# A change to a kernel

A Trainium2 kernel in raw Bass. Each change is traced through the code before it is run; then its result is given, and at the end why.

## The inputs

From the reference program:

~~~python
D_MODEL = 1024
BATCH = 1
SEQ = 1024
DEPTH = 2
DEC_BATCH = 8
DEC_SEQ = 4
PAST_LEN = 256
PAGE_SIZE = 128
N_MIXERS = 2
N_CONV_LAYERS = (DEPTH + 1) // 2
N_ATTN_LAYERS = DEPTH // 2
N_HEADS = 16
HEAD_DIM = D_MODEL // N_HEADS
CONV_WIDTH = 3
D_FF = 2816
Q_BLOCK = 128
NORM_EPS = 1e-6
SB_BIAS_MEAN = -6.0
kernel_name = "hybrid_shortconv_stickbreaking_convffn_step"
_drawn_inputs = setup_inputs
def setup_inputs(seed: int = 0) -> dict:
    key = jax.random.key(seed)
    ks = jax.random.split(key, 24)
    n_pages = PAST_LEN // PAGE_SIZE
    n_used = DEC_BATCH * n_pages
    n_pool = (5 * n_used + 3) // 4
    nrm = jax.random.normal
    f32 = jnp.float32
    d, w = D_MODEL, CONV_WIDTH
    perm = jax.random.permutation(ks[0], n_pool)[:n_used]
    page_table = perm.reshape(DEC_BATCH, n_pages).astype(jnp.int32)
    return {
        "x_prompt": nrm(ks[1], (BATCH, SEQ, d), f32),
        "x_sample": nrm(ks[2], (DEC_BATCH, DEC_SEQ, d), f32),
        "cache_k": nrm(ks[3], (N_ATTN_LAYERS, n_pool, PAGE_SIZE, N_HEADS, HEAD_DIM), f32),
        "cache_v": nrm(ks[4], (N_ATTN_LAYERS, n_pool, PAGE_SIZE, N_HEADS, HEAD_DIM), f32),
        "state_conv": nrm(ks[5], (N_CONV_LAYERS, DEC_BATCH, w - 1, d), f32),
        "state_ffn": nrm(ks[6], (DEPTH, DEC_BATCH, w - 1, D_FF), f32),
        "page_table": page_table,
        "norm_mix": 1.0 + 0.02 * nrm(ks[7], (DEPTH, d), f32),
        "norm_ffn": 1.0 + 0.02 * nrm(ks[8], (DEPTH, d), f32),
        "norm_final": 1.0 + 0.02 * nrm(ks[9], (d,), f32),
        "w_sc_in": nrm(ks[10], (N_CONV_LAYERS, d, 3 * d), f32) * d ** -0.5,
        "w_sc_dw": nrm(ks[11], (N_CONV_LAYERS, w, d), f32) * w ** -0.5,
        "w_sc_out": nrm(ks[12], (N_CONV_LAYERS, d, d), f32) * d ** -0.5,
        "w_qkv": nrm(ks[13], (N_ATTN_LAYERS, d, 3 * d), f32) * d ** -0.5,
        "w_o": nrm(ks[14], (N_ATTN_LAYERS, d, d), f32) * d ** -0.5,
        "sb_bias": SB_BIAS_MEAN + 0.5 * nrm(ks[19], (N_ATTN_LAYERS, N_HEADS), f32),
        "w_ffn_up": nrm(ks[15], (DEPTH, d, 2 * D_FF), f32) * d ** -0.5,
        "w_ffn_dw": nrm(ks[16], (DEPTH, w, D_FF), f32) * w ** -0.5,
        "b_ffn_dw": 0.01 * nrm(ks[17], (DEPTH, D_FF), f32),
        "w_ffn_down": nrm(ks[18], (DEPTH, D_FF, d), f32) * D_FF ** -0.5,
    }
def setup_inputs(seed=0):
    import zlib
    import numpy as np
    out = dict(_drawn_inputs(seed))
    spreads = {}
    factors = {'norm_final': 8.123,
     'sb_bias': 29.728,
     'b_ffn_dw': 8.0,
     'cache_k': 8.0,
     'cache_v': 8.0,
     'w_o': 8.0}
    for name, (base, spread) in spreads.items():
        noise = np.random.default_rng([zlib.crc32(name.encode()), seed]).standard_normal(out[name].shape)
        drawn = base * np.exp(spread * noise) if base else spread * noise
        out[name] = __import__('jax').numpy.asarray(drawn.astype(out[name].dtype))
    for name, factor in factors.items():
        out[name] = (out[name] * factor).astype(out[name].dtype)
    return out
~~~

## The kernel

This version passes the check below. Parts that the changes do not touch are left out, as marked.

~~~python
import concourse.bass as bass
from concourse import mybir
from contextlib import ExitStack
P = 128
D = 1024
KC = D // P
SEQ = 1024
NB, NT = 8, 4
NS = NB * NT
T = SEQ + NS
TJ = 3
TW = T // TJ
# ... lines 13 to 24 left out
T_QKV = T_FFN0 + N_FFN
# ... lines 26 to 28 left out
RAW, SPLIT = 2, 3
UNROLL = RAW * SPLIT
# ... lines 31 to 33 left out
TRIP_FILLS = 4 + KC
FULL = {}
FREE = {}
def _count():
    full, free = [0, 0], [0, 0]
    def phase(name, full0, full1, free0=None, free1=None):
        FULL[name] = tuple(full)
        FREE[name] = tuple(free)
        full[0] += full0
        full[1] += full1
        free[0] += full0 if free0 is None else free0
        free[1] += full1 if free1 is None else free1
# ... lines 46 to 48 left out
    phase("wo", KC // 2 - 1, KC // 2, KC // 2, KC // 2)
    phase("ffn1", (FFN_OUT - KC) // 2, (FFN_OUT - KC) // 2)
    phase("end", 0, 0)
_count()
M_SC, M_FFN = 0, (KC, KC + FC)
BLOCKS = TJ * KC
# ... lines 55 to 61 stand in the diff
B_SC_IN, B_SC_OUT, B_FFN0, B_WO, B_FFN1 = 0, TJ, 2 * TJ, 2 * TJ + BLOCKS, 3 * TJ + BLOCKS
TAKEN_FFN0, TAKEN_FFN1 = 0, BLOCKS
RING, QUAD_BANK, MEAN_BANK = 6, 6, 7
# ... lines 65 to 80 stand in the diff
WIDTH = [P * (i + 1) for i in TILE]
WIDE = [i >= 4 for i in TILE]
N_WIDE = sum(WIDE)
CHUNKS = 3 * TJ
PER_HEAD = 2 * STEPS
PER_TURN = 2 * (STEPS + N_WIDE)
PER_SECOND = 2 * N_WIDE
PER_VALUES = STEPS + N_WIDE
# ... lines 89 to 94 stand in the diff
    return 2 * (s + sum(WIDE[:s])) + 2 * u + h + 1
def values_done(s, u):
    if s < 0:
        return values_done(s + STEPS, u) - PER_VALUES
    return s + 1 + sum(WIDE[:s + u])
def second_done(s):
    return 2 * sum(WIDE[:s + 1])
def pair_count(pair, more=None):
    if more is None:
# ... lines 104 to 107 left out
def build(nc, x_in, weights, taps_sc, taps_ffn, state_sc, state_ffn, gains, bias_heads, bias_rows,
# ... lines 109 to 114 left out
    with ctx:
# ... lines 116 to 118 left out
        ctx.enter_context(nc.sbuf_tensor("arena", [P, arena // 4], f32))
# ... lines 120 to 134 left out
        h_hi = sb("h_hi", [P, KC, T], f32r)
        h_lo = sb("h_lo", [P, KC, T], f32r)
# ... lines 137 to 158 left out
        rstd = sb("rstd", [P, T])
# ... lines 160 to 166 left out
        total = sb("total", [P, T])
# ... lines 168 to 172 left out
        a_hi = sb("a_hi", [P, 2, 2, T], f32r)
        a_lo = sb("a_lo", [P, 2, 2, T], f32r)
# ... lines 175 to 202 left out
        bank = [ctx.enter_context(nc.psum_tensor(f"bank{n}", [P, 3 if n < 2 else 2, 512], f32)) for n in range(3)]
        out = [bank[0], bank[1]]
        spare = bank[2]
        def result(s):
            return out[s][:, :, 0:TW]
        score = [out[1][:, 0:2, :].rearrange("p a b -> p (a b)"), spare[:, :, :].rearrange("p a b -> p (a b)")]
        def wide(t):
            return t.rearrange("p (a b) -> p a b", a=TJ)
        def projected(n):
            return bank[n // 3][:, n % 3, 0:TW]
        def tokens(j):
# ... lines 214 to 219 stand in the diff
        def page_v(n, g):
            c = 4 * (n % 2) + 2 * g
            return pages_at[n // 2][:, c:c + 2, 512:1024]
        def square_of(nth, c):
            n = c % SQUARE_RING
            return (square + (c_gate if nth else y))[n // TJ][:, tokens(n % TJ)]
        def sem(name):
            return ctx.enter_context(nc.semaphore(name))
        raw_loaded = [sem(f"raw_loaded{n}") for n in range(RAW)]
        w_high = sem("w_high")
        w_split = sem("w_split")
# ... lines 231 to 236 left out
        taken = [sem("taken0"), sem("taken1")]
# ... lines 238 to 249 left out
        quads = sem("quads")
        quad_copied = sem("quad_copied")
        block_full = sem("block_full")
# ... lines 253 to 261 left out
        lin_taken = sem("lin_taken")
# ... lines 263 to 269 left out
        rstd_made = sem("rstd_made")
# ... lines 271 to 273 left out
        squared = sem("squared")
        summed = sem("summed")
# ... lines 276 to 282 left out
        a_ready = sem("a_ready")
# ... lines 284 to 290 left out
        turn_done = sem("turn_done")
        first_copied = sem("first_copied")
# ... lines 293 to 311 left out
        block = ctx.enter_context(nc.Block())
# ... lines 313 to 427 left out
        def _(pe):
            def three(o, w, c0, hi, lo, first, last, counts=False):
                mm = nc.tensor.matmul(o, w_hi[w][:, c0:c0 + P], hi, start=first, stop=False)
                if counts:
                    mm.then_inc(w_used, 1)
                nc.tensor.matmul(o, w_hi[w][:, c0:c0 + P], lo, start=False, stop=False)
                return nc.tensor.matmul(o, w_lo[w][:, c0:c0 + P], hi, start=False, stop=last)
            def mean_of(nth, j, n):
                pe.wait_ge(summed, summed_by(nth, j))
                nc.tensor.matmul(projected(n), mean[:, :], total[:, tokens(j)], start=True, stop=True).then_inc(mean_full, 1)
# ... lines 438 to 440 left out
            def last_mean(nth):
                pe.wait_ge(root_made, TJ * nth + 1)
                mean_of(nth, 2, 6)
            def linear(tile, ring, s, fill, midway=None):
                pe.wait_ge(w_split, tile + (RAW + 1))
                pe.wait_ge(taken[s], fill + 1)
                for k in range(KC):
                    for j in range(TJ):
                        mm = three(out[s][:, j, 0:TW], ring, k * P, h_hi[:, k, tokens(j)],
                                   h_lo[:, k, tokens(j)], k == 0, k == KC - 1, k == j == 0)
                    if midway is not None:
                        midway(k)
                mm.then_inc(full[s], 1)
            def first_linear(tile, s, fill, h_base):
                pe.wait_ge(w_split, tile + (RAW + 1))
                pe.wait_ge(taken[s], fill + 1)
                for j in range(TJ):
                    for k in range(KC):
                        pe.wait_ge(h_ready, h_base + j * KC + k + 1)
                        mm = three(out[s][:, j, 0:TW], tile % SPLIT, k * P, h_hi[:, k, tokens(j)],
                                   h_lo[:, k, tokens(j)], k == 0, k == KC - 1, k == j == 0)
                mm.then_inc(full[s], 1)
            def opening_tile():
                pe.wait_ge(taken[1], FREE["sc_in"][1] + 1)
                for j in range(TJ):
                    for k in range(KC + 1):
                        o = out[1][:, j, 0:TW]
                        if k < KC:
# ... lines 469 to 471 left out
                            mm = nc.tensor.matmul(o, w_hi[0][:, k * P:k * P + P], h_hi[:, k, tokens(j)], start=k == 0, stop=False)
                            if j == k == 0:
                                mm.then_inc(w_used, 1)
                        if k:
                            c0 = (k - 1) * P
                            pe.wait_ge(h_ready, j * KC + k)
                            nc.tensor.matmul(o, w_hi[0][:, c0:c0 + P], h_lo[:, k - 1, tokens(j)], start=False, stop=False)
                            if j == 0 and k == 1:
                                pe.wait_ge(first_half, 1)
                            if j == 0 and k == KC // 2 + 1:
                                pe.wait_ge(w_split, RAW + 1)
                            mm = nc.tensor.matmul(o, w_lo[0][:, c0:c0 + P], h_hi[:, k - 1, tokens(j)], start=False, stop=k == KC)
                mm.then_inc(full[1], 1)
            def second_tile():
                pe.wait_ge(second_high, 1)
                pe.wait_ge(taken[0], FREE["sc_in"][0] + 1)
                for j in range(TJ):
                    mm = nc.tensor.matmul(out[0][:, j, 0:TW], w_hi[1][:, 0:P], h_hi[:, 0, tokens(j)], start=True, stop=False)
                    if j == 0:
                        mm.then_inc(w_used, 1)
                    nc.tensor.matmul(out[0][:, j, 0:TW], w_hi[1][:, 0:P], h_lo[:, 0, tokens(j)], start=False, stop=False)
                pe.wait_ge(second_low, 1)
                for j in range(TJ):
                    nc.tensor.matmul(out[0][:, j, 0:TW], w_lo[1][:, 0:P], h_hi[:, 0, tokens(j)], start=False, stop=False)
                for k in range(1, KC):
# ... lines 497 to 504 stand in the diff
                pe.wait_ge(taken[s], fill + 1)
                for j in range(TJ):
                    for k in range(KC):
                        mm = three(out[s][:, j, 0:TW], tile % SPLIT, k * P, h_hi[:, k, tokens(j)],
                                   h_lo[:, k, tokens(j)], k == 0, k == KC - 1, k == j == 0)
                    mm.then_inc(block_full, 1)
            def tiles_of(name, tile0, h_base):
                for k in range(KC):
                    s = (k + 1) % 2
                    fill = FREE[name][s] + k // 2
                    if k == 0:
                        first_linear(tile0, s, fill, h_base)
                    elif k == KC - 1:
                        last_linear(tile0 + k, s, fill)
                    else:
                        linear(tile0 + k, (tile0 + k) % SPLIT, s, fill)
            def up(tile, ring0, k0, name, trip, h_base=None, norm=None):
                for n in range(4):
                    s = (k0 + n + 1) % 2
                    fill = trip * TRIP_FILLS + (FREE[name][s] + (k0 + n) // 2)
                    if n == 0 and h_base is not None:
                        first_linear(tile, s, fill, h_base)
                        means(norm)
                    else:
                        linear(tile + n, (ring0 + n) % SPLIT, s, fill,
                               (lambda k: k == 2 and last_mean(norm)) if n == 1 and norm is not None else None)
            def down(tile, ring0, k0, name, trip, slot, group, early_release):
                order = [(f, kk) for f in range(KC) for kk in range(2)]
# ... lines 533 to 535 left out
                for f, kk in order:
                    s = (k0 + f + 1) % 2
                    if f == 0:
                        pe.wait_ge(w_split, tile + (RAW + 1 + kk))
                        pe.wait_ge(a_ready, group * 2 + (3 + kk))
                    if kk == 0:
                        pe.wait_ge(taken[s], trip * TRIP_FILLS + (FREE[name][s] + (k0 + f) // 2 + 1))
                    for j in range(TJ):
                        mm = three(out[s][:, j, 0:TW], (ring0 + kk) % SPLIT, f * P,
                                   a_hi[:, slot, kk, j * TW:(j + 1) * TW],
                                   a_lo[:, slot, kk, j * TW:(j + 1) * TW], kk == 0, kk == 1,
                                   j == 0 and (f, kk) in (order[0], release))
# ... lines 548 to 582 stand in the diff
                name = f"ffn{layer}"
                t0 = (T_FFN0, T_FFN1)[layer]
                g0 = layer * PAIRS
                up(t0, t0, 0, name, 0, (H_FFN0, H_FFN1)[layer], (1, 3)[layer])
                for i in range(FFN_TRIPS):
# ... lines 588 to 596 left out
            for n in range(WARM):
                nc.tensor.matmul(projected(MEAN_BANK)[:, 0:P], mean[:, :], mean[:, :], start=True, stop=True)
            pe.wait_ge(made, 3)
            def sc_in(trip):
                for n in range(6):
                    s = (n + 1) % 2
                    tile, fill = trip * 6 + n, trip * 3 + (FREE["sc_in"][s] + n // 2)
                    if tile == 0:
                        opening_tile()
                    elif tile == 1:
                        second_tile()
# ... lines 608 to 614 stand in the diff
            ffn(0)
            def scores(count, s, par):
                i, width = TILE[s], WIDTH[s]
                pe.wait_ge(keep_done, count(PER_HEAD, 2 * s + 2))
                for n0 in range(0, width, 512):
                    n1 = min(n0 + 512, width)
# ... lines 621 to 627 left out
            def project(count, n, bank_n, chunks=range(KC), h_base=None):
                w, j = n // TJ, n % TJ
                ring = (T_QKV + w) % SPLIT
                for k in chunks:
                    if k == 0 and j == 0:
# ... lines 633 to 640 stand in the diff
                for h in range(2):
                    if u == 0:
                        pe.wait_ge(weighed, count(PER_HEAD, 2 * s + h + 2))
                    if u == 1:
                        pe.wait_ge(first_copied, count(PER_HEAD, 2 * s + h + 1 + FIRST_0))
                    elif s == 0:
                        pe.wait_ge(v_ready, count(2, 2))
                    elif WIDE[s - 1]:
                        pe.wait_ge(second_copied, count(PER_SECOND, second_done(s - 1) - 1 + h))
# ... lines 650 to 656 stand in the diff
                pe.wait_ge(lin_taken, count(CHUNKS, CHUNKS))
                pe.wait_ge(first_copied, count(PER_HEAD, FIRST_0))
                for b in range(QT):
                    mm = nc.tensor.transpose(turned[b // 4][:, b % 4 * P:(b % 4 + 1) * P],
                                             v_t[:, b * P:(b + 1) * P], ident[:, :])
                mm.then_inc(v_turned, 1)
            def values(count, s, u, new_values=False):
                i = TILE[s]
                if u == 0:
                    pe.wait_ge(first_copied, count(PER_HEAD, 2 * s + 2 + FIRST_0))
# ... lines 667 to 675 left out
                for b in blocks(s, u):
                    for h in range(2):
                        cols = slice(DH * h, DH * h + DH)
                        mm = nc.tensor.matmul(attended[cols, i % 4 * P:(i % 4 + 1) * P], v_rows[:, b, cols],
                                              w[h][:, b - 4 * u, :], start=b == 0, stop=b == i)
                mm.then_inc(pv_done, 1)
            def attend(count, after, par):
                for s in range(STEPS):
                    if s + 1 < STEPS:
                        scores(count, s + 1, par)
                    else:
                        pe.wait_ge(lin_taken, after(CHUNKS, 2 * TJ))
                        scores(after, 0, 1 - par)
                    if s == 0:
                        turn_v(count)
                    elif WIDE[s - 1]:
                        values(count, s - 1, 1)
                    ahead = {0: 6, STEPS - 1: KC}.get(s, 0)
                    if ahead:
                        pe.wait_ge(lin_taken, after(CHUNKS, s))
# ... lines 696 to 703 stand in the diff
                        project(after, s, 0, range(ahead, KC))
                    values(count, s, 0)
                    if WIDE[s]:
                        turn(count, s, 1)
            first = pair_count(0)
            for n in range(CHUNKS):
                if n < RING:
                    pe.wait_ge(block_taken, TAKEN_FFN0 + BLOCKS - RING + n + 1)
                else:
                    pe.wait_ge(lin_taken, n - TJ + 1)
# ... lines 714 to 720 stand in the diff
                    pe.wait_ge(lin_taken, 2 * TJ)
                    scores(first, 0, 0)
            for pair in range(KC - 1):
                attend(pair_count(pair), pair_count(pair + 1), pair % 2)
            def turn_new():
                pe.wait_ge(v_copied, KC)
                pe.wait_ge(att_out, 2 * (KC - 1) + OUT_0)
                for c in range(KC):
                    to = (sample_bank, attended)[c // 4]
                    mm = nc.tensor.transpose(to[0:NS, c % 4 * P:(c % 4 + 1) * P], v_s[:, c, :], ident[:, :])
                mm.then_inc(s_vturned, 1)
# ... lines 732 to 760 left out
            def sample_values(bp):
# ... lines 762 to 768 left out
                for page in range(PAGES):
                    for r in range(0, P, 32):
                        b, g = r // 64, r // 32 % 2
                        mm = nc.tensor.matmul(sample_bank[r:r + 32, :], w_ts[:, page, r:r + 32],
                                              page_v(2 * (bp % 2) + b, page)[:, g, :], start=False,
                                              stop=page == PAGES - 1, skip_group_check=True)
                mm.then_inc(s_full, 1)
            def sample_out(bp):
                pe.wait_ge(s_o_rows, bp + 1)
                for cc in range(KC // 2):
                    mm = nc.tensor.transpose(sample_bank[:, cc * P:(cc + 1) * P], o_rows[:, cc * P:(cc + 1) * P], ident[:, :])
                mm.then_inc(s_o_turned, 1)
# ... lines 781 to 806 left out
            sum_four(4, QUADS - 1)
            fold_mean(4, 2)
        @block.scalar
        def _(act):
            def act_op(o, i, func=ACT.Copy, **kw):
                return nc.scalar.activation(o, i, func, **kw)
# ... lines 813 to 816 left out
            def high(nth, f, j):
                act_op(h_hi[:, f, tokens(j)], x[:, f, tokens(j)], scale=gain[:, nth, f:f + 1]).then_inc(h_high, 1)
            def square_block(nth, f, j, nth_square):
                if nth_square >= 2:
                    act.wait_ge(summed, SUM_BASE[nth] + nth_square - 1)
# ... lines 822 to 831 stand in the diff
            def root(nth, j, n):
                act.wait_ge(mean_full, TJ * nth + j + 1)
                act_op(total[:, tokens(j)], projected(n), ACT.Sqrt, bias=eps[:, 0:1]).then_inc(root_made, 1)
            def roots(nth):
                for j in range(TJ):
                    root(nth, j, 6 + j % 2)
            def copy_gate(m):
                n, k = m % 2, 3 * m
                s = (k + 1) % 2
                act.wait_ge(convolved, m + 1)
                act.wait_ge(full[s], FULL["sc_in"][s] + k // 2 + 1)
                act_op(wide(c_gate[n][:, :]), result(s)).then_inc(taken[s], 1)
            def first_norm():
                act.preload_act_table(ACT.Sqrt)
                for j in range(TJ):
                    for f in range(KC):
                        act.wait_ge(x_loaded[f] if j == 0 else x_rest[j - 1][2 * f // KC], 16)
                        high(0, f, j)
                    if j == 1:
# ... lines 851 to 870 stand in the diff
                    s = (f + 1) % 2
                    act.wait_ge(taken[s], FREE[name][s] + f // 2 + 2)
                    if f >= 2:
                        act.wait_ge(summed, SUM_BASE[nth] + f - 1)
                    act_op(square[f % 2][:, :], x[:, f, :], ACT.Square).then_inc(squared, 1)
                for j in range(TJ):
                    act.wait_ge(block_full, base + j + 1)
# ... lines 878 to 883 left out
            def norm_of_ffn():
                act.preload_act_table(ACT.Sqrt)
                for c in range(BLOCKS):
                    act.wait_ge(block_taken, TAKEN_FFN0 + c + 1)
                    high(2, c % KC, c // KC)
                    square_in_ring(2, c)
                    if c in COPY_AT:
                        copy_sums(2, COPY_AT.index(c))
                    if c == ROOT_AT:
                        root(2, 0, MEAN_BANK)
                root(2, 1, MEAN_BANK)
                copy_sums(2, 2)
                root(2, 2, MEAN_BANK)
            def final_norm():
                act.preload_act_table(ACT.Sqrt)
                for c in range(BLOCKS):
# ... lines 900 to 902 left out
                    if f >= Y_BY_DVE[j]:
                        act_op(y_rows[:, f, tokens(j)], x[:, f, tokens(j)], scale=gain[:, 4, f:f + 1]).then_inc(y_gained, 1)
# ... lines 905 to 910 left out
            def split_mixed(ready, begun=0):
                for j in range(TJ):
                    for f in range(begun if j == 0 else 0, KC):
                        ready(f, j)
                        act_op(h_hi[:, f, tokens(j)], mixed[:, f, tokens(j)]).then_inc(h_high, 1)
            def split_early(chunks):
                act.wait_ge(s_scored, NB // 2)
                for f in chunks:
                    act_op(h_hi[:, f, tokens(0)], mixed[:, f, tokens(0)]).then_inc(h_high, 1)
            def samples(m, par, states, kept):
                tokens = ext[par][:, CW - 1 + SEQ:CW - 1 + T].rearrange("p (b t) -> p b t", t=NT)
                act_op(smp[par][:, :, CW - 1:], tokens).then_inc(smp_full, 1)
                act_op(smp[par][:, :, 0:CW - 1], states).then_inc(smp_full, 1)
                act_op(kept[:, 0:CW - 1], ext[par][:, SEQ:SEQ + CW - 1]).then_inc(smp_full, 1)
                act_op(kept[:, CW - 1:].rearrange("p (b t) -> p b t", t=CW - 1),
                       tokens[:, :, NT - CW + 1:]).then_inc(smp_full, 1)
            def ffn_chunk(m, par, chunk, layer, k, trip, slot, group):
                name = f"ffn{layer}"
                s = (k + 1) % 2
                act.wait_ge(taken[s], trip * TRIP_FILLS + (FREE[name][s] + k // 2 + 2))
# ... lines 931 to 960 left out
            act_op(bias_h[:, 1, :], bias_h[:, 0, :], scale=-1.0).then_inc(negated, 1)
            act_op(bias_r[:, 1:2], bias_r[:, 0:1], scale=-1.0).then_inc(negated, 1)
            for m in range(KC):
# ... lines 964 to 967 left out
                act.wait_ge(taken[s], FREE["sc_in"][s] + k // 2 + 2)
# ... lines 969 to 971 left out
            def mixed_ready(f, j):
                if f == 0:
                    act.wait_ge(block_full, B_SC_IN + j + 1)
# ... lines 975 to 977 left out
            act.wait_ge(taken[s], FREE["sc_in"][s] + (3 * (KC - 2) + 2) // 2 + 2)
# ... lines 979 to 986 left out
            def new_tokens(count, dst, src, copied):
                act_op(dst[:, ds(count(1, 0), 1), :].rearrange("p o t -> p (o t)"), src[:, SEQ:T]).then_inc(copied, 1)
            def bias_of(count, par):
                act_op(bias_pair[par][:, :, :], bias_h[:, :, ds(count(2, 0), 2)]).then_inc(pair_bias_set, 1)
                act.wait_ge(pair_bias_set, count(1, 1))
            def store_k(count, par):
                act.wait_ge(lin_taken, count(CHUNKS, TJ))
# ... lines 994 to 996 left out
            def keep_q(count, par):
                act.wait_ge(lin_taken, count(CHUNKS, 2 * TJ))
                new_tokens(count, q_s, q_t[par], q_copied)
            def store_v(count):
                act.wait_ge(lin_taken, count(CHUNKS, CHUNKS))
# ... lines 1002 to 1004 left out
            def sigmoids(count, s, par):
                for h in range(2):
# ... lines 1007 to 1009 left out
                    act.wait_ge(turn_done, count(PER_TURN, turns(before, int(WIDE[before]), h) + TURN_0))
                    act_op(beta[s % 2][h][:, 0:width], score[h][:, 0:width], ACT.Sigmoid,
                           bias=bias_pair[par][:, 0, h:h + 1]).then_inc(beta_done, 1)
                    act.wait_ge(scanned, count(PER_HEAD, 2 * s + h + 1))
                    act_op(keep[h][:, 0:width], score[h][:, 0:width], ACT.Sigmoid, scale=-1.0,
                           bias=bias_pair[par][:, 1, h:h + 1]).then_inc(keep_done, 1)
            def copy_first(count, s):
# ... lines 1017 to 1025 stand in the diff
                for h in range(2):
                    act.wait_ge(turn_done, count(PER_TURN, turns(s, 1, h) + TURN_0))
                    act_op(w_second[h][:, 0:n, :].rearrange("p a b -> p (a b)"),
                           turned[h][:, 0:n * P]).then_inc(second_copied, 1)
            def take_attended(count, s, u, half):
                act.wait_ge(pv_done, count(PER_VALUES, values_done(s, u) + VALUES_0))
                act_op(mixed[:, ds(count(1, 0), 1), 512 * half:512 * half + 512].rearrange("p o t -> p (o t)"),
                       attended).then_inc(att_out, 1)
            def attend(count, after, par):
                for s in range(STEPS):
# ... lines 1036 to 1039 left out
                    if s + 1 < STEPS:
                        sigmoids(count, s + 1, par)
                    elif after is not None:
                        bias_of(after, 1 - par)
                        sigmoids(after, 0, 1 - par)
# ... lines 1045 to 1047 left out
                    if s == 4 and after is not None:
                        store_k(after, 1 - par)
                    if s == STEPS - 1:
# ... lines 1051 to 1065 left out
            def copy_new():
                act.wait_ge(s_vturned, 1)
                for n, bank_n in enumerate((sample_bank, attended)):
                    act_op(v_new[:, 512 * n:512 * n + 512], bank_n[0:NS, :]).then_inc(s_vnew, 1)
            def sample_sigmoids(bp):
# ... lines 1071 to 1074 left out
                act_op(beta_s[:, :], z, ACT.Sigmoid, bias=bias_r[:, 0:1]).then_inc(s_beta, 1)
                act_op(keep_s[:, :], z, ACT.Sigmoid, scale=-1.0, bias=bias_r[:, 1:2]).then_inc(s_keep, 1)
            def sample_copy(bp):
# ... lines 1078 to 1081 left out
                act_op(w_ts[0:NS, PAGES, :], sample_bank[0:NS, PAST:PAST + P]).then_inc(s_wt, 1)
            def sample_rows(bp):
# ... lines 1084 to 1086 left out
                act_op(o_rows[:, :], sample_bank).then_inc(s_o_rows, 1)
# ... lines 1088 to 1130 left out
        def _(dve):
            V = nc.vector
            for s in range(2):
                dve.sem_inc(taken[s], 1)
# ... lines 1135 to 1139 left out
            dve.sem_inc(turn_done, TURN_0)
            dve.sem_inc(pv_done, VALUES_0)
            dve.sem_inc(first_copied, FIRST_0)
            dve.sem_inc(att_out, OUT_0)
            dve.sem_inc(a_ready, 2)
# ... lines 1145 to 1150 left out
            def low(nth, f, j):
                dve.wait_ge(h_high, H_BASE[nth] + KC * j + f + 1)
                V.scalar_tensor_tensor(h_lo[:, f, tokens(j)], x[:, f, tokens(j)], gain[:, nth, f:f + 1],
                                       h_hi[:, f, tokens(j)].bitcast(f32), ALU.mult, ALU.subtract).then_inc(h_ready, 1)
            def sum_block(nth, f, j, nth_sum):
                dve.wait_ge(squared, SQ_BASE[nth] + nth_sum + 1)
                if f == 0:
                    V.tensor_copy(total[:, tokens(j)], square[0][:, tokens(j)]).then_inc(summed, 1)
                else:
                    dve.wait_ge(summed, SUM_BASE[nth] + nth_sum)
                    V.tensor_tensor(total[:, tokens(j)], total[:, tokens(j)], square[f % 2][:, tokens(j)],
                                    ALU.add).then_inc(summed, 1)
            def invert(nth, j):
                dve.wait_ge(root_made, TJ * nth + j + 1)
                V.reciprocal(rstd[:, tokens(j)], total[:, tokens(j)]).then_inc(rstd_made, 1)
            def invert_all(nth):
                for j in range(TJ):
                    invert(nth, j)
                dve.wait_ge(rstd_made, TJ * (nth + 1))
            H_BASE = {0: H_SC_IN, 1: H_FFN0, 2: H_QKV, 3: H_FFN1}
            def first_norm():
                for j in range(TJ):
                    for f in range(KC):
# ... lines 1174 to 1190 stand in the diff
                    n = SUM_BASE[nth] + f
                    dve.wait_ge(squared, SQ_BASE[nth] + f + 1)
                    if f == 0:
                        V.tensor_copy(total[:, :], square[0][:, :]).then_inc(summed, 1)
                    else:
                        dve.wait_ge(summed, n)
                        V.tensor_tensor(total[:, :], total[:, :], square[f % 2][:, :], ALU.add).then_inc(summed, 1)
                f, added = KC - 1, TJ * (nth // 2)
                s = (f + 1) % 2
                for j in range(TJ):
                    dve.wait_ge(block_full, base + j + 1)
                    V.tensor_tensor(x[:, f, tokens(j)], x[:, f, tokens(j)], out[s][:, j, 0:TW], ALU.add).then_inc(x_added, 1)
# ... lines 1203 to 1207 left out
                dve.sem_inc(taken[s], 1)
                invert_all(nth)
            def add_block(base, c):
                j, f = c // KC, c % KC
                dve.wait_ge(block_full, base + c + 1)
                V.tensor_tensor(x[:, f, tokens(j)], x[:, f, tokens(j)], projected(RING_BANK[c % RING]), ALU.add).then_inc(block_taken, 1)
            def norm_of_ffn():
                for c in range(BLOCKS + 1):
# ... lines 1216 to 1219 left out
            def final_norm():
# ... lines 1221 to 1224 left out
                for j in range(1, TJ):
                    if j == TJ - 1:
                        invert(4, j)
                    dve.wait_ge(rstd_made, TJ * 4 + j + 1)
                    for f in range(Y_BY_DVE[j]):
                        V.scalar_tensor_tensor(y_rows[:, f, tokens(j)], x[:, f, tokens(j)], gain[:, 4, f:f + 1],
                                               rstd[:, tokens(j)], ALU.mult, ALU.mult).then_inc(y_made, 1)
# ... lines 1232 to 1236 left out
            def conv(m, par, tap):
                e, o = ext[par], y[par]
                V.tensor_scalar(o[:, 0:SEQ], e[:, 0:SEQ], tap(0), None, ALU.mult).then_inc(tapped, 1)
                dve.wait_ge(smp_full, m * 4 + 2)
                q, r = smp[par], y[par][:, SEQ:T].rearrange("p (b t) -> p b t", t=NT)
                V.tensor_scalar(r, q[:, :, 0:NT], tap(0), None, ALU.mult).then_inc(tapped, 1)
                for n in range(1, CW):
# ... lines 1244 to 1250 left out
                    last = V.scalar_tensor_tensor(r, q[:, :, n:n + NT], tap(n), r, ALU.mult, ALU.add)
# ... lines 1252 to 1300 left out
            V.tensor_tensor(rstd2[:, :], rstd[:, :], rstd[:, :], ALU.mult).then_inc(squared_rstd, 1)
            dve.wait_ge(squared_rstd, 1)
            def sc_in_chunk(i, n, last=False):
# ... lines 1304 to 1308 left out
                dve.wait_ge(taken[gate], i * 3 + (FREE["sc_in"][gate] + (k - 1) // 2 + 2))
                V.tensor_tensor(c_gate[n][:, :], c_gate[n][:, :], rstd2[:, :], ALU.mult).then_inc(c_scaled, 1)
                dve.wait_ge(c_scaled, m + 1)
                dve.wait_ge(full[s], i * 3 + (FULL["sc_in"][s] + k // 2 + 1))
                V.tensor_tensor(wide(ext[n][:, CW - 1:]), wide(c_gate[n][:, :]), result(s), ALU.mult).then_inc(taken[s], 1)
                dve.wait_ge(taken[s], i * 3 + (FREE["sc_in"][s] + k // 2 + 2))
# ... lines 1315 to 1318 left out
                V.tensor_tensor(y[n][:, :], y[n][:, :], rstd[:, :], ALU.mult).then_inc(y_scaled, 1)
                dve.wait_ge(y_scaled, m + 1)
                if last:
                    for j in range(TJ):
                        dve.wait_ge(block_full, B_SC_IN + j + 1)
                        V.tensor_tensor(mixed[:, m, tokens(j)], y[n][:, tokens(j)], out[s][:, j, 0:TW],
                                        ALU.mult).then_inc(mixed_made, 1)
                        split_mixed(H_SC_OUT, j)
                    dve.wait_ge(mixed_made, TJ)
                    dve.sem_inc(taken[s], 1)
                else:
                    dve.wait_ge(full[s], i * 3 + (FULL["sc_in"][s] + k // 2 + 1))
                    V.tensor_tensor(mixed[:, ds(m, 1), :].rearrange("p o (a b) -> p (o a) b", a=TJ),
                                    wide(y[n][:, :]), result(s), ALU.mult).then_inc(taken[s], 1)
# ... lines 1333 to 1340 left out
            def take(count, n, par, reuse):
                j = n % TJ
                block = slice(j * TW, (j + 1) * TW)
                if reuse is not None and n == 0:
                    dve.wait_ge(k_stored, reuse(16, 16))
                    dve.wait_ge(k_copied, reuse(1, 1))
                if reuse is not None and n == TJ:
                    dve.wait_ge(q_copied, reuse(1, 1))
                if reuse is not None and n == 2 * TJ:
# ... lines 1350 to 1362 stand in the diff
                    V.tensor_copy(v_rows[:, 4 * n:4 * n + 4, :].rearrange("p a b -> p (a b)"),
                                  turned[n]).then_inc(v_ready, 1)
            def weigh(count, s, h):
                n, width, w = 2 * s + h, WIDTH[s], beta[s % 2][h]
                dve.wait_ge(beta_done, count(PER_HEAD, n + 1))
# ... lines 1368 to 1370 left out
                V.tensor_tensor_scan(prod[:, width - 1:0:-1], back, back, 1.0,
                                     ALU.mult, ALU.bypass).then_inc(scanned, 1)
                dve.wait_ge(scanned, count(PER_HEAD, n + 3))
                V.tensor_tensor(w[:, 0:width - 1], w[:, 0:width - 1], prod[:, 1:width],
                                ALU.mult).then_inc(weighed, 1)
            def attend(count, after, par):
                for s in range(STEPS):
                    if s:
                        take(after, s - 1, 1 - par, count)
                    if s == 0:
                        copy_v(count)
                    if s + 1 < STEPS:
                        weigh(count, s + 1, 0)
                        weigh(count, s + 1, 1)
                    else:
                        take(after, s, 1 - par, count)
# ... lines 1387 to 1392 left out
            dve.wait_ge(rstd_made, TJ * 2 + 2)
# ... lines 1394 to 1396 left out
            dve.wait_ge(rstd_made, TJ * 3)
# ... lines 1398 to 1419 left out
            def sample_weigh(bp):
# ... lines 1421 to 1425 left out
                V.tensor_tensor_scan(prod_s[:, n - 1:0:-1], back, back, 1.0, ALU.mult, ALU.bypass).then_inc(s_scan, 1)
# ... lines 1427 to 1483 left out
    tokens = np.concatenate([a["x_prompt"].reshape(SEQ, D), a["x_sample"].reshape(NS, D)])
# ... lines 1485 to 1551 left out
~~~

## The check

Each version is built for the chip and then run in the instruction-level simulator with its race detector on. The run must end, and the outputs must be finite and agree with the reference within bounds. A version can fail by a data race, a semaphore race, a deadlock, NaN or inf, wrong values, a read of memory that it has not written, or a refusal by the build. The simulator fills memory that was never written with NaN and refuses most reads of bytes that still belong to an earlier tile. The race detector takes semaphore waits and drains, with what follows from them, as order. Queue order serves between TensorE's matmuls and transposes, except in the row-tile case below; on another engine it does not order a compute instruction's write after an earlier compute instruction's read, whatever the distance. It also counts as data races, when nothing orders them, two engines on one PSUM bank and 32-partition quadrant, reads included; two matmuls from different row tiles of one tiling mode into one bank and quadrant; and two Pool instructions in which different Q7 cores both read or both write the same 16 partitions, the cores being counted from each operand's start partition. A wait on an engine's compute instruction covers its earlier compute instructions. Most reads of SBUF or PSUM bytes last written under another tensor's name are refused, padding included.

## Change 1, to the kernel above

~~~diff
--- before.py
+++ after.py
@@ -55,7 +55,7 @@
 H_SC_IN, H_SC_OUT, H_FFN0, H_QKV, H_WO, H_FFN1 = (BLOCKS * n for n in range(6))
 SQUARES = (BLOCKS, KC - 1 + TJ, BLOCKS, KC - 1 + TJ, BLOCKS)
 SQ_BASE = [sum(SQUARES[:n]) for n in range(len(SQUARES))]
-SUMS = (TJ * (KC - 1), KC - 1 + TJ, 0, KC - 1 + TJ, 0)
+SUMS = (0, KC - 1 + TJ, 0, KC - 1 + TJ, 0)
 SUM_BASE = [sum(SUMS[:n]) for n in range(len(SUMS))]
 QUADS = BLOCKS // 4
 SQUARE_RING = 4 * TJ
@@ -65,16 +65,12 @@
 WARM = 9
 RING_BANK = [3, 4, 5, 0, 1, 2]
 FIRST_BANK = RING_BANK + [0, 1, 2]
-QUADS_IN = ((6, 10, 14, 18, 22), (6, 10, 14, 17, 22))
+QUADS_IN = ((10, 10, 18, 18), (10, 10, 17, 17, 22))
 MEANS_IN = ((16,), (14, 19))
 COPY_AT, ROOT_AT = (12, 20), 17
 FINAL_COPY_AT, FINAL_ROOT_AT = (12, 17), (15, 20)
 def summed_by(nth, j):
-    return SUM_BASE[nth] + ((KC - 1) * (j + 1) if nth == 0 else KC - 1 + j + 1)
-def adds(c):
-    return (KC - 1) * (c // KC) + c % KC
-def quad_base(nth):
-    return nth // 2 - 1
+    return SUM_BASE[nth] + (KC * (j + 1) if SUMS[nth] == BLOCKS else KC - 1 + j + 1)
 QT = SEQ // P
 STEPS = QT
 TILE = [QT - 1 - s for s in range(STEPS)]
@@ -89,6 +85,7 @@
 TURN_0, VALUES_0, FIRST_0, OUT_0 = 4, 5, 1, 1
 def blocks(s, u):
     return range(4 * u, min(4 * u + 4, TILE[s] + 1))
+USED_AT = ((1, KC - 1), (0, KC - 1), (1, 0))
 def turns(s, u, h):
     if s < 0:
         return turns(s + STEPS, u, h) - PER_TURN
@@ -214,6 +211,11 @@
             return slice(j * TW, (j + 1) * TW)
         turned = [out[0][:, 2, :], out[1][:, 2, :]]
         attended = out[0][:, 1, :]
+        late = out[1][:, 2, 0:TW]
+        def turned_to(s, h, n):
+            if s == STEPS - 1:
+                return turned[0][:, h * P:h * P + min(n, P)]
+            return turned[h][:, 0:n]
         sample_bank = out[0][:, 0, :]
         def page_k(n):
             return pages_at[n // 2][:, :, 2 * PG * (n % 2):2 * PG * (n % 2) + 2 * PG]
@@ -497,8 +499,10 @@
                     for j in range(TJ):
                         mm = three(out[0][:, j, 0:TW], 1, k * P, h_hi[:, k, tokens(j)],
                                    h_lo[:, k, tokens(j)], False, k == KC - 1)
-                    if k in (1, 4):
-                        mean_of(0, (1, 4).index(k), 6 + (1, 4).index(k))
+                    if k in (2, 4, 7):
+                        pair_of_sums(0, (2, 4, 7).index(k))
+                    if k in (3, 6):
+                        fold_mean(0, k // 3 - 1)
                 mm.then_inc(full[0], 1)
             def last_linear(tile, s, fill):
                 pe.wait_ge(w_split, tile + (RAW + 1))
@@ -548,35 +552,45 @@
                     if kk == 1:
                         mm.then_inc(full[s], 1)
             def last_down(tile, name_after, group, base, nth, mean_after):
-                for kk in range(2):
-                    pe.wait_ge(w_split, tile + (RAW + 1 + kk))
-                    pe.wait_ge(a_ready, group * 2 + (3 + kk))
+                def half(c, kk):
+                    j, f = c // KC, c % KC
+                    return three(projected(RING_BANK[c % RING]), (tile + kk) % SPLIT, f * P, a_hi[:, 0, kk, tokens(j)],
+                                 a_lo[:, 0, kk, tokens(j)], kk == 0, kk == 1, (c, kk) in ((0, 0), (BLOCKS - 1, 1)))
+                pe.wait_ge(w_split, tile + (RAW + 1))
+                pe.wait_ge(a_ready, group * 2 + 3)
+                s = RING_BANK[0] // TJ
+                pe.wait_ge(taken[s], FREE[name_after][s] + 1)
+                for c in range(TJ):
+                    half(c, 0)
+                pe.wait_ge(w_split, tile + (RAW + 2))
+                pe.wait_ge(a_ready, group * 2 + 4)
                 for c in range(BLOCKS):
-                    j, f = c // KC, c % KC
-                    if c in (0, TJ):
+                    if c == TJ:
                         s = RING_BANK[c] // TJ
                         pe.wait_ge(taken[s], FREE[name_after][s] + 1)
                     if c >= RING:
                         pe.wait_ge(block_taken, base + c - RING + 1)
-                    for kk in range(2):
-                        mm = three(projected(RING_BANK[c % RING]), (tile + kk) % SPLIT, f * P, a_hi[:, 0, kk, tokens(j)],
-                                   a_lo[:, 0, kk, tokens(j)], kk == 0, kk == 1,
-                                   (c, kk) in ((0, 0), (BLOCKS - 1, 1)))
-                    mm.then_inc(block_full, 1)
-                    if c in QUADS_IN[nth // 4]:
-                        sum_four(nth, QUADS_IN[nth // 4].index(c))
+                    if c >= TJ:
+                        half(c, 0)
+                    half(c, 1).then_inc(block_full, 1)
+                    for n, after in enumerate(QUADS_IN[nth // 4]):
+                        if c == after:
+                            sum_four(nth, n)
                     if c in mean_after:
                         fold_mean(nth, mean_after.index(c))
             def sum_four(nth, n):
                 pe.wait_ge(squared, SQ_BASE[nth] + 4 * n + 4)
                 if n % 2 == 0 and n:
-                    pe.wait_ge(quad_copied, TJ * quad_base(nth) + n // 2)
+                    pe.wait_ge(quad_copied, TJ * (nth // 2) + n // 2)
                 for g in range(4):
                     mm = nc.tensor.matmul(projected(QUAD_BANK)[32 * g:32 * g + 32, :], mean[:, 0:32], square_of(nth, 4 * n + g),
                                           start=n % 2 == 0, stop=n % 2 == 1, skip_group_check=True)
                 mm.then_inc(quads, 1)
+            def pair_of_sums(nth, j):
+                sum_four(nth, 2 * j)
+                sum_four(nth, 2 * j + 1)
             def fold_mean(nth, j):
-                pe.wait_ge(quad_copied, TJ * quad_base(nth) + j + 1)
+                pe.wait_ge(quad_copied, TJ * (nth // 2) + j + 1)
                 pe.wait_ge(root_made, TJ * nth + j)
                 nc.tensor.matmul(projected(MEAN_BANK), fold[:, :], quad[:, :], start=True, stop=True).then_inc(mean_full, 1)
             def ffn(layer):
@@ -608,7 +622,7 @@
                     elif tile == N_SC_IN - 1:
                         last_linear(tile, s, fill)
                     else:
-                        linear(tile, n % SPLIT, s, fill, (lambda k: k == 1 and last_mean(0)) if tile == 2 else None)
+                        linear(tile, n % SPLIT, s, fill, (lambda k: k == 1 and fold_mean(0, 2)) if tile == 2 else None)
             for i in range(KC // 2):
                 sc_in(i)
             tiles_of("sc_out", T_SC_OUT, H_SC_OUT)
@@ -633,8 +647,9 @@
                         pe.wait_ge(w_split, count(3, T_QKV + w + (RAW + 1)))
                     if h_base is not None:
                         pe.wait_ge(h_ready, h_base + j * KC + k + 1)
-                    mm = three(projected(bank_n), ring, k * P, h_hi[:, k, j * TW:(j + 1) * TW],
-                               h_lo[:, k, j * TW:(j + 1) * TW], k == 0, k == KC - 1, j == k == 0)
+                    o = late if bank_n is None else projected(bank_n)
+                    mm = three(o, ring, k * P, h_hi[:, k, j * TW:(j + 1) * TW],
+                               h_lo[:, k, j * TW:(j + 1) * TW], k == 0, k == KC - 1, (j, k) == USED_AT[w])
                     if k == KC - 1:
                         mm.then_inc(lin_full, 1)
             def turn(count, s, u):
@@ -650,7 +665,7 @@
                     else:
                         pe.wait_ge(first_copied, count(PER_HEAD, 2 * (s - 1) + h + 1 + FIRST_0))
                     for b in blocks(s, u):
-                        mm = nc.tensor.transpose(turned[h][:, (b - 4 * u) * P:(b - 4 * u + 1) * P],
+                        mm = nc.tensor.transpose(turned_to(s, h, 4 * P)[:, (b - 4 * u) * P:(b - 4 * u + 1) * P],
                                                  beta[s % 2][h][:, b * P:(b + 1) * P], ident[:, :])
                     mm.then_inc(turn_done, 1)
             def turn_v(count):
@@ -696,8 +711,7 @@
                         project(after, s, 0, range(ahead))
                     turn(count, s, 0)
                     if s == STEPS - 1:
-                        pe.wait_ge(lin_taken, after(CHUNKS, STEPS))
-                        project(after, STEPS, 0)
+                        project(after, STEPS, None)
                     else:
                         if not ahead:
                             pe.wait_ge(lin_taken, after(CHUNKS, s))
@@ -714,7 +728,7 @@
                 project(first, n, FIRST_BANK[n], h_base=H_QKV if n < TJ else None)
                 if n == 0:
                     fold_mean(2, 1)
-                    sum_four(2, QUADS - 1)
+                    pair_of_sums(2, 2)
                 if n == 1:
                     fold_mean(2, 2)
                 if n == 2 * TJ:
@@ -822,10 +836,10 @@
                 act_op(square[f % 2][:, tokens(j)], x[:, f, tokens(j)], ACT.Square).then_inc(squared, 1)
             def square_in_ring(nth, c):
                 if c >= SQUARE_RING:
-                    act.wait_ge(quads, QUADS * quad_base(nth) + (c - SQUARE_RING) // 4 + 1)
+                    act.wait_ge(quads, QUADS * (nth // 2) + (c - SQUARE_RING) // 4 + 1)
                 act_op(square_of(nth, c), x[:, c % KC, tokens(c // KC)], ACT.Square).then_inc(squared, 1)
             def copy_sums(nth, j):
-                act.wait_ge(quads, QUADS * quad_base(nth) + 2 * (j + 1))
+                act.wait_ge(quads, QUADS * (nth // 2) + 2 * (j + 1))
                 if j:
                     act.wait_ge(mean_full, TJ * nth + j)
                 act_op(quad[:, :], projected(QUAD_BANK)).then_inc(quad_copied, 1)
@@ -851,20 +865,15 @@
                         act.wait_ge(raw_loaded[1], 16)
                         act_op(w_hi[1][:, :], raw[1][:, :]).then_inc(second_high, 1)
                 for c in range(BLOCKS):
-                    j, f = c // KC, c % KC
-                    if f == 0:
-                        to = total[:, tokens(j)]
-                    else:
-                        if c >= SQUARE_RING:
-                            act.wait_ge(summed, adds(c - SQUARE_RING))
-                        to = square_of(0, c)
-                    act_op(to, x[:, f, tokens(j)], ACT.Square).then_inc(squared, 1)
-                    if c == SQUARE_RING - 1:
-                        copy_gate(0)
+                    square_in_ring(0, c)
+                    if c in (11, 19):
+                        copy_sums(0, c // 10 - 1)
                     if c == 2 * KC + 1:
-                        root(0, 0, 6)
-                root(0, 1, 7)
-                root(0, 2, 6)
+                        root(0, 0, MEAN_BANK)
+                copy_gate(0)
+                root(0, 1, MEAN_BANK)
+                copy_sums(0, 2)
+                root(0, 2, MEAN_BANK)
             def norm_of_projection(nth, name, base):
                 act.preload_act_table(ACT.Sqrt)
                 for f in range(KC - 1):
@@ -1017,9 +1026,9 @@
                 n = len(blocks(s, 0))
                 act.wait_ge(pv_done, count(PER_VALUES, values_done(s - 1, 0) + VALUES_0))
                 for h in range(2):
-                    act.wait_ge(turn_done, count(PER_TURN, turns(s, 0, h) + TURN_0))
+                    act.wait_ge(turn_done, count(PER_TURN, turns(s, 0, 1 if s == STEPS - 1 else h) + TURN_0))
                     act_op(w_first[h][:, 0:n, :].rearrange("p a b -> p (a b)"),
-                           turned[h][:, 0:n * P]).then_inc(first_copied, 1)
+                           turned_to(s, h, n * P)).then_inc(first_copied, 1)
             def copy_second(count, s):
                 n = len(blocks(s, 1))
                 act.wait_ge(pv_done, count(PER_VALUES, values_done(s - 1 if s else 3 - STEPS, 1) + VALUES_0))
@@ -1174,17 +1183,7 @@
                         low(0, f, j)
                 dve.wait_ge(second_high, 1)
                 V.tensor_tensor(w_lo[1][:, :], raw[1][:, :], w_hi[1][:, :].bitcast(f32), ALU.subtract).then_inc(second_low, 1)
-                for c in range(BLOCKS):
-                    j, f = c // KC, c % KC
-                    dve.wait_ge(squared, c + 1)
-                    if f:
-                        dve.wait_ge(summed, adds(c) - 1)
-                        V.tensor_tensor(total[:, tokens(j)], total[:, tokens(j)], square_of(0, c), ALU.add).then_inc(summed, 1)
-                    if c == 2 * KC + 3:
-                        invert(0, 0)
-                invert(0, 1)
-                invert(0, 2)
-                dve.wait_ge(rstd_made, TJ)
+                invert_all(0)
             def norm_of_projection(nth, name, base):
                 for f in range(KC - 1):
                     add_x(f, name, f, 0)
@@ -1350,13 +1349,14 @@
                     dve.wait_ge(v_stored, reuse(16, 16))
                     dve.wait_ge(v_copied, reuse(1, 1))
                 bank_n = 0 if reuse is not None else FIRST_BANK[n]
+                o = late if reuse is not None and n == CHUNKS - 1 else projected(bank_n)
                 dve.wait_ge(lin_full, count(CHUNKS, n + 1))
                 if n // TJ == 1:
                     V.scalar_tensor_tensor(q_t[par][:, block], projected(bank_n), DH ** -0.5, rstd[:, block],
                                            ALU.mult, ALU.mult).then_inc(lin_taken, 1)
                 else:
                     dst = k_t[par] if n < TJ else v_t
-                    V.tensor_tensor(dst[:, block], projected(bank_n), rstd[:, block], ALU.mult).then_inc(lin_taken, 1)
+                    V.tensor_tensor(dst[:, block], o, rstd[:, block], ALU.mult).then_inc(lin_taken, 1)
             def copy_v(count):
                 dve.wait_ge(v_turned, count(1, 1))
                 for n in range(2):
~~~

### Trace

1. Hunks in order.
- `SUMS[0]` becomes 0, which shifts `SUM_BASE`. `QUADS_IN` is regrouped, and `adds` and `quad_base` go.
- `USED_AT` is new: three points for the `w_used` increment in `project`.
- `late` (bank 5) and `turned_to` are new.
- `second_tile` gets `pair_of_sums` and `fold_mean` for norm 0 (banks 6, 7).
- `last_down` starts three blocks with kk = 0. `sum_four` and `fold_mean` count from `nth // 2`.
- `sc_in` tile 2 calls `fold_mean(0, 2)` at k = 1.
- `project` may write `late`; `turn` uses `turned_to`; `attend` drops one `lin_taken` wait.
- The first QKV loop does `pair_of_sums(2, 2)`.
- ACT: `square_in_ring` and `copy_sums` serve norm 0, and `copy_gate(0)` moves after the squares. `copy_first` waits for h = 1 on the last step.
- DVE: norm 0's additions go, leaving `invert_all(0)`. `take` reads `late` for n = 8.

2. Constants. KC = 8, TJ = 3, BLOCKS = 24, QUADS = 6, SQUARE_RING = 12. `SUMS` = (0,10,0,10,0), so `SUM_BASE` = [0,0,10,10,20]. `SQ_BASE` = [0,24,34,58,68]. Norm 1 waits `summed` at 0+f, and DVE's first increment is now norm 1's f = 0; these agree. `summed_by(1, j)` = 8+j, also right. `quads` grows by 6 per ring norm (0, 2, 4) and `quad_copied` by 3, so the bases 6·(nth//2) and 3·(nth//2) fit.

3. Does norm 0 deadlock between PE and ACT? ACT does squares 0–11 freely, then `copy_sums(0,0)` needs quads 2.
- PE at k=2: sums 0 and 1 need squared 4 and 8. Quads 2.
- ACT copies (`quad_copied` 1), then c=12..15 need quads 1 and c=16..19 need 2.
- PE at k=3: `fold_mean(0,0)` needs quad_copied 1, root_made 0; mean_full 1. At k=4: sums 2, 3 need squared 12, 16 and quad_copied 1; quads 4.
- ACT c=17: root needs mean_full 1. c=19: copy needs quads 4, mean_full 1. c=20..23 need quads 3.
- PE at k=6: fold needs quad_copied 2, root_made 1. At k=7: sums 4, 5 need squared 20, 24 and quad_copied 2.
- ACT: `copy_gate(0)` needs `full[1]`, given by `opening_tile`. It releases `taken[1]`, which tile 2 needs. `root(0,1)` needs mean_full 2, and `copy_sums(0,2)` needs quads 6.
- PE in tile 2: fold needs quad_copied 3, root_made 2. `root(0,2)` follows, then DVE's `invert_all(0)`.

No cycle. DVE blocks on `root_made` 3 only after its `low` calls and `second_low`, so the opening tiles have what they need from it.

4. Are banks 6 and 7 shared unsafely? ACT reads bank 6 after `quads`. PE's next even sum waits `quad_copied`; the odd sum precedes the copy. Bank 7 is refilled after `root_made` and read after `mean_full`. The sum accumulates with start on even n, one quadrant per g, and blocks 8j..8j+7 form sums 2j and 2j+1, so each pair is one token block. `out[0]`'s open group lies in banks 0–2, outside the zero region, which the Trainium skill (PSUM page) gives as one bank by the quadrants written.

5. Buffers of norm 0. Squares go to `square` and `y`, the latter written by ACT before PE reads. Reuse at c ≥ 12 waits for the sum that read c−12. Who overwrites `y` next? DVE's conv, after `invert_all(0)`, which follows root 2, mean_full 3, quad_copied 3 and quads 6: all PE reads are done. `square` in norm 1 is rewritten by ACT, which itself waited quads 6. `total` is written by ACT's root, read by reciprocal, and DVE waits `rstd_made` 3 before going on; norm 1's write is ordered.

6. `fold` is now read far earlier. Is it written by then? Its writer and its place in memory are in left-out lines, as is `quad`'s place. The printed line before it is `pe.wait_ge(made, 3)`, ahead of `sc_in`. `quad` itself is written whole by `copy_sums` before each fold. No printed line shows a fault.

7. `last_down`. Blocks 0–2 with kk=0 open groups in banks 3, 4, 5 after `taken[1]`; c=0..2 then finish with kk=1. c=3 waits `taken[0]`, c ≥ 6 waits `block_taken`. Three open groups in three banks do not clear one another's bits. The `w_used` points (0,0) and (23,1) are still each met once, and the last kk=0 matmul precedes (23,1).

8. Sum schedule for norm 2. At c=10: squared 8, needing only blocks 0–7. c=16: the fold needs the copy at ACT's c=12, quads 2 given. c=18: sums 2, 3 need squared 16, quad_copied 4. ACT's root at 17 and copy at 20 are fed. `fold_mean(2,1)` precedes `pair_of_sums(2,2)`, which needs quad_copied 5, squared 24; squares 20–23 need the third sum only. All met.
Norm 4: sums 2, 3 at c=17 need squared 16, and the copy at ACT's 17 needs them. PE has issued block 17 by then, so block 15's square comes. The fold at 19, root at 20 and sum 4 at 22 (squared 20) follow. Part of `final_norm` is left out.

9. `USED_AT`. w=0 counts at n=1,k=7; w=1 at n=3,k=7; w=2 at n=7,k=0. Each is met once in either chunk split (0–5 then 6–7, or 0–7). A later increment only strengthens a release. Can it starve a load? Each increment falls before its own tile ends, while with three split buffers the released slot serves a later tile. The splitter's lines are left out, so an inline wait there stays unseen.

10. `late` is bank 5, the same bank as `turned[1]`. At s=7, TILE is 0: one block. Both heads transpose into bank 2, columns 0–127 and 128–255. PE's h=0 waits first_copied 14 (s=6, h=0 read out), and h=1 waits 15, so bank 5 has been read too. Does ACT read bank 2 while PE writes head 1? `copy_first` waits `turns(7,0,1)` = 24 for both heads, so no.

11. n=8 then writes bank 5 behind those waits on PE. The dropped `lin_taken` 8 guarded bank 0, which n=8 no longer touches. DVE's `take` n=8 reads `late` after lin_full 9. The next PE write to bank 5 is `turn_v`, after `lin_taken` CHUNKS; bank 2's next write there waits first_copied. Score banks 3, 4, 6, 7 do not overlap. The next bank-0 project waits `lin_taken` `after(CHUNKS, 0)`. In the first pair `reuse` is None, so FIRST_BANK[8] = 2 matches on both sides.

12. Weighing. Every count and bank handover in the printed lines closes. The riskiest new access is the n=8 projection into bank 5; `first_copied` in `turn` closes it before, and `lin_taken` in `turn_v` after. The remaining doubt is in the left-out `fold`/`quad` set-up and the weight splitter. The forecast is a pass.

Verdict before the run: it passes the check (chance of passing: 77 in 100).

### Result

The version failed with a data race.

~~~text
PsumBankConflict: PSUM bank conflict (core 0): Activation READ(bank2) and the earlier PE WRITE(bank2) both use PSUM bank 6, partitions 0-31, and nothing orders them: the earlier instruction is PE instruction #136 and engine Activation is only synchronized with PE instructions through #126.
Prior Instruction I-907 :  PE Matmult wait:S[quad_copied]>=1 out=[dt.float32@bank2_set:[[1024, 32], [1, 352]]] in=[dt.float32@y0_86_set+704:[[1056, 128], [1, 352]], dt.float32@mean_60_set:[[128, 128], [1, 32]]] start_tensor_calc=True stop_tensor_calc=False tile_size=(128, 32) tile_position=(0, 0) 
Current Instruction I-18178 : ACT Activation wait:S[quads]>=2 out=[dt.float32@quad_94_set:[[352, 128], [1, 352]]] in=[dt.float32@bank2_set:[[1024, 128], [1, 352]], 0, 1, 0] func=ActivationFunctionType.Copy  update:S[quad_copied]++1
~~~

## Trying a fix

The PE line is `sum_four(0, 2)`, g = 0: `y0` at +704 is ring entry 8, so c = 8, and its wait is `quad_copied` >= 1. The Activation line is a `copy_sums` with `quads` >= 2, which in norm 0 means j = 0. The first copy, at c = 11, satisfies PE's wait, so the clash comes from a second copy with j = 0. The change's `c // 10 - 1` yields 0 for c = 11 and also 0 for c = 19. The copy at c = 19 thus waits for `quads` 2 instead of 4 and skips `mean_full` 1, while PE is writing bank 6 again. Step 3 of the trace took j = 1 there. The repair must supply 0 and 1; indexing the tuple does, as `COPY_AT.index(c)` does in norm 2. The similar `k // 3 - 1` gives 0 and 1 correctly.

~~~diff
--- before.py
+++ after.py
@@ -868,5 +868,5 @@
                     square_in_ring(0, c)
                     if c in (11, 19):
-                        copy_sums(0, c // 10 - 1)
+                        copy_sums(0, (11, 19).index(c))
                     if c == 2 * KC + 1:
                         root(0, 0, MEAN_BANK)
~~~

The copy at c = 19 now waits for `quads` 4 and `mean_full` 1. PE gives these at k = 4 and k = 3, needing only `squared` 16, `quad_copied` 1 and `root_made` 0, so no cycle forms. Bank 6 is read after sum 3, and `quad` is rewritten after the first fold. No count changes. The remaining risk is a second fault that the first one hid, in the left-out weight splitting or the later attention handovers; a pass is likelier. Chance of passing: 82 in 100.

The patched version passed the check.

The pass confirms that c = 19 needed index 1; the patched version was not run on a chip. The patch cures the fault: `copy_sums(0, 1)` now reads bank 6 only after sums 2 and 3, and nothing of the change is given up. The wait for `mean_full` 1 that the second call had skipped adds no order, because `root(0, 0, MEAN_BANK)` at c = 17 already waited for it. The printed lines show no other place to mend.

## Why change 1 failed

The check's bank rule decides, and the Trainium skill's PSUM page supports it: unguarded ScalarE reads against TensorE writes in one bank and quadrant can collide. Before the change, norm 0 made no copies of bank 6; ACT read its means of token blocks 0 and 2 there after `mean_full`, and `root_made` held back the refill. A chip could also copy unfinished sums, giving a wrong mean for token block 1 (not run).

The trace in hindsight. Step 3 went wrong: "c=19: copy needs quads 4, mean_full 1". It did not evaluate `c // 10 - 1`, although the expression and the body of `copy_sums` were both printed; two divisions would have shown it.

Step 4 rests on the same mistake: "the odd sum precedes the copy" holds for the first copy and for `copy_sums(0, 2)`, but not for the call at c = 19. `quad_copied` cannot protect that read, because sum 2 waits for 1, which the first copy supplies. The count still reaches 3, so the deadlock walk could not expose the slip.

Step 12's "Every count and bank handover in the printed lines closes" is false for that reason. The doubt it placed on the `fold` set-up was beside the point: the patched version passes with that set-up as it was.

To carry over. When a change derives a call's index from a loop value by arithmetic, as `c // 10 - 1` does, evaluate it at every listed value before using the semaphore threshold that the index selects; totals that balance do not show that each call waits for its own fill.
